# A change to a kernel

A Trainium2 kernel in raw Bass. Each change is traced through the code before it is run; then its result is given, and at the end why.

## The inputs

From the reference program:

~~~python
D_MODEL = 1024
BATCH = 1
SEQ = 1024
DEPTH = 2
CHUNK = 64
N_META = 16
Q_BLOCK = 128
HEAD_DIM = 64
DIFF_WIDTH = D_MODEL // 2
FOX_WIDTH = D_MODEL - DIFF_WIDTH
DIFF_HEADS = DIFF_WIDTH // (2 * HEAD_DIM)
FOX_HEADS = FOX_WIDTH // HEAD_DIM
ROT_DIM = HEAD_DIM // 4
ROPE_THETA = 500000.0
RMS_EPS = 1e-6
SUBLN_EPS = 1e-5
COL_SIZES = (DIFF_WIDTH, DIFF_WIDTH, DIFF_WIDTH, DIFF_WIDTH,
             FOX_WIDTH, FOX_WIDTH, FOX_WIDTH, FOX_HEADS, FOX_WIDTH)
D_IN = 4 * DIFF_WIDTH + 4 * FOX_WIDTH + FOX_HEADS
DEPTH_2 = 1
CTX_LEN = 256
GRID_W = 64
RET_W = D_MODEL // 2
RET_HEADS = 4
RET_HEAD_DIM = RET_W // RET_HEADS
FOURIER_W = D_MODEL - RET_W
FOURIER_GROUPS = 4
FOURIER_GROUP_DIM = FOURIER_W // FOURIER_GROUPS
MIX_W = RET_W + FOURIER_W
IN_W = 4 * RET_W + FOURIER_W
D_FF = ((8 * D_MODEL // 3 + 127) // 128) * 128
CONV_WIDTH = 3
CHUNK_2 = 128
ROPE_BASE = 10000.0
NORM_EPS = 1e-6
N_MOD = 6
_drawn_inputs = setup_inputs
def setup_inputs(seed=0):
    out = dict(first_inputs(seed))
    for name, value in second_inputs(seed + 1).items():
        if name != "x":
            out[name + "_2"] = value
    return out
def setup_inputs(seed=0):
    import zlib
    import numpy as np
    out = dict(_drawn_inputs(seed))
    spreads = {}
    factors = {'forget_bias': 3.333, 'subln_gain': 5.236, 'conv_b_2': 5.707}
    for name, (base, spread) in spreads.items():
        noise = np.random.default_rng([zlib.crc32(name.encode()), seed]).standard_normal(out[name].shape)
        drawn = base * np.exp(spread * noise) if base else spread * noise
        out[name] = __import__('jax').numpy.asarray(drawn.astype(out[name].dtype))
    for name, factor in factors.items():
        out[name] = (out[name] * factor).astype(out[name].dtype)
    return out
~~~

## The kernel

This version passes the check below. Parts that the changes do not touch are left out, as marked.

~~~python
from contextlib import ExitStack
import numpy as np
import concourse.bass as bass
from concourse import mybir
F32 = mybir.dt.float32
F32R = mybir.dt.float32r
ALU = mybir.AluOpType
ACT = mybir.ActivationFunctionType
AX = mybir.AxisListType
SEQ = 1024
NM = 16
L = SEQ + NM
D = 1024
KT = 8
CH = [(0, 352), (352, 344), (696, 344)]
CH2 = [(0, 512), (512, 512)]
LAM_INIT = [0.8 - 0.6 * float(np.exp(-0.3 * l)) for l in range(2)]
NEG = -1e30
DFF = 2816
FT = DFF // 128
# ... lines 21 to 24 left out
        self.sem, self.n, self.value = sem, 0, {}
    def mark(self, key, by=1):
        self.n += by
        assert self.value.setdefault(key, self.n) == self.n, key
        return self.sem, by
    def landed(self, key):
        return self.mark(key, 16)
    def at(self, key):
        return self.sem, self.value[key] if Count.strict else self.value.get(key, 1)
# ... lines 34 to 39 left out
class Banks:
    def __init__(self):
        self.freed = [None] * 8
        self.place = {}
# ... lines 44 to 46 left out
    def take(self, key, freed_by, among, but=None):
        return self.hold(key, freed_by, min((b for b in among if b != but), key=lambda b: self.taken[b]))
    def hold(self, key, freed_by, b):
        before, self.freed[b] = self.freed[b], freed_by
        self.place[key] = b
# ... lines 52 to 62 left out
def build(nc, A, S, O):
    ctx = ExitStack()
    with ctx:
# ... lines 66 to 68 left out
        def count(name):
            c = Count(ctx.enter_context(nc.semaphore(name)))
            counts.append(c)
            return c
        def f(x):
            return x.bitcast(F32)
        PS = ctx.enter_context(nc.psum_tensor("PS", [128, 8, 512], F32))
        PSf = PS[:, :, :].rearrange("p a b -> p (a b)")
        AH = sb("AH", [128, KT, L], F32R)
        AL = sb("AL", [128, KT, L], F32R)
# ... lines 79 to 83 left out
        SM = sb("SM", [128, 64])[:, :]
        COLS = sb("COLS", [128, 96])[:, :]
# ... lines 86 to 114 left out
        RSTD = SM[:, 8:26]
        G1 = SM[:, 30:54].rearrange("p (a k) -> p a k", a=3)
        LG = SM[:, 54:62]
        EPS = SM[:, 62:63]
        B1 = COLS[:, 32:56].rearrange("p (a k) -> p a k", a=3)
        SEL2 = COLS[:, 20:22]
        hs, os_, xs, ada, adap = S["hs"], S["os"], S["xs"], S["ada"], S["adap"]
# ... lines 122 to 130 left out
        at = [0]
        def carve(n):
            v = R[:, at[0]:at[0] + n]
            at[0] += n
            assert at[0] <= RW, at[0]
            return v
        def c3(a, b):
            return carve(a * b).rearrange("p (a b) -> p a b", a=a)
# ... lines 139 to 144 left out
        at[0] = 12704
# ... lines 146 to 150 left out
        at[0] = 19696
        FG = carve(1024)
        LAT = [[Vf[:, 0:1024], Vf[:, 1024:2048]], [TMP[:, 0:1024], FIN[:, 0:1024]]]
        at[0] = 0
# ... lines 155 to 160 left out
        at[0] = 4160
        CO, SI = carve(1024), carve(1024)
        Q2, K2h, OH = carve(1024), carve(1024), carve(1024)
        VM = c3(8, 128)
        at[0] += 64
        T1, T2b = c3(2, 512), c3(2, 512)
        KM = c3(8, 128)
        VZ = c3(8, 256)
        PV = c3(8, 256)
        QX = c3(2, 1024)
        SS = c3(8, 128)
        T3, T4 = c3(2, 512), c3(2, 512)
        at[0] = keep
        FTt = c3(4, 1024)
        CD = carve(256)
        MX = c3(8, 1024)
# ... lines 177 to 185 stand in the diff
        G = c3(FT, 1024)
        GAf, XLf, Jf, J2f = G[:, 8, :], G[:, 9:17, :], CU[:, 0, :], CU[:, 1, :]
        PLAN, WI = [], {}
        def weight(key, src, split=True):
            WI[key] = len(PLAN)
            PLAN.append((src, split))
        def ada_weight(i):
            c, kk = i // 2, i % 2
            weight(("ada", i), A["w_ada_2"][0][512 * kk:512 * kk + 512, 256 * c:256 * c + 256].rearrange("(k p) n -> p k n", p=128), False)
        def out_weights(name, w):
            for q in range(4):
                for kk in range(2):
                    weight((name, q, kk), w[512 * kk:512 * kk + 512, 256 * q:256 * q + 256]
# ... lines 199 to 252 left out
        def parts(l, g, bi):
            blk = BLOCKS[l][bi]
            tiles = [8] if blk == (8,) else [8] + list(range(blk[1] + 1))
# ... lines 256 to 426 left out
        tile_in = [count(f"tile_in{i}") for i in range(9)]
        squared, root, logged, rstd = count("squared"), count("root"), count("logged"), count("rstd")
        scaled, fill_tr, fill_hi, fill_lo, fill_tb = count("scaled"), count("fill_tr"), count("fill_hi"), count("fill_lo"), count("fill_tb")
        lat_hi = count("lat_hi")
        gemm_mm, proj_out = count("gemm_mm"), count("proj_out")
# ... lines 432 to 442 left out
        out_mm, out_added = count("out_mm"), count("out_added")
        tile_out = [count(f"tile_out{i}") for i in range(4)]
# ... lines 445 to 452 left out
        o_mm, oh_out, oh_sq, ms_mm, ms_v = count("o_mm"), count("oh_out"), count("oh_sq"), count("ms_mm"), count("ms_v")
        oh_v, oh_stored, tanh2, gate2 = count("oh_v"), count("oh_stored"), count("tanh2"), count("gate2")
        mx_in = count("mx_in")
# ... lines 456 to 462 stand in the diff
                                                                count("end_v"), count("out_done"))
        def stored(what, t):
            return tile_out[t // 2].at((what, t | 1))
        banks = Banks()
        ALL, FEW = range(8), (5, 6, 7)
# ... lines 468 to 470 left out
        def mm3(e, out, wh, wl, xh, xl, start, stop):
            mm(e, out, wh, xh, start, False)
            mm(e, out, wh, xl, False, False)
# ... lines 474 to 477 left out
        def bank(b):
            return PS[:, b, :]
        def tensor_fill(e, tag, tiles, freed_by):
            for gi in range(0, len(tiles), 4):
                for k in range(KT):
                    b, free = banks.take((tag, gi, k), [(freed_by, (tag, gi, k))], ALL)
                    for c, kk in free or ():
                        e.wait_ge(*c.at(kk))
                    o = 0
                    for i, x in enumerate(tiles[gi:gi + 4]):
                        if k == 0:
                            e.wait_ge(*scaled.at((tag, gi + i)))
                        r = x.shape[0]
                        m = tr(e, bank(b)[:, o:o + r], x[:, 128 * k:128 * k + 128])
# ... lines 492 to 502 stand in the diff
                    r = x.shape[0]
                    m = tr(e, bank(b)[:, 128 * i:128 * i + r], x[:, 128 * k:128 * k + 128])
                m.then_inc(*fill_tr.mark((l, p, k)))
        def tensor_chunk(e, w, key, c, n, freed_by, among, end):
            t = split_slot(w)
            wh = WH[:, t, :].rearrange("p (k m) -> p k m", k=KT)
            wl = WL[:, t, :].rearrange("p (k m) -> p k m", k=KT)
            b, free = banks.take(key, freed_by, among)
            for cc, kk in free or ():
                e.wait_ge(*cc.at(kk))
            e.wait_ge(*w_lo.at(w))
            for k in range(KT):
                m = mm3(e, bank(b)[:, 0:n], wh[:, k, :], wl[:, k, :], AH[:, k, c:c + n], AL[:, k, c:c + n], k == 0, k == KT - 1)
            m.then_inc(*gemm_mm.mark(key))
            if end:
                W_OVER[w] = (gemm_mm, key)
        def tensor_attention(e, l):
            at_work = [None]
            def turn_bank(key, freed_by):
                b, free = banks.take(key, [freed_by], FEW, at_work[0])
# ... lines 523 to 575 left out
            def step_scores(g, j):
# ... lines 577 to 582 left out
                for b in held:
                    _, free = banks.hold(("s", l, g, j), [(exped, (l, g, j, 1))], b)
# ... lines 585 to 615 left out
                for i in range(max(len(work[0]), len(work[1]))):
                    for m in (1, 0):
                        if i < len(work[m]):
                            q, k, a, b, first = work[m][i]
# ... lines 620 to 644 left out
            def step_av(g, bi):
# ... lines 646 to 655 left out
                tiles = [t for part in parts(l, g, bi) for t in part]
# ... lines 657 to 674 left out
        def tensor_out(e, name, tiles, first, freed_by, order=None, after=None, between=None, x=(AH, AL)):
            xh, xl = x
            nt = len(tiles)
            order = order or list(range((nt + 1) // 2))
            for q in range(4):
                held = []
                for p in range((nt + 1) // 2):
                    held.append(banks.take((name, q, p), [freed_by(q, p)], ALL))
                def part(kk, t):
                    w = WI[name, q, kk]
                    s = split_slot(w)
                    b, free = held[t // 2]
                    if kk == 0 and t % 2 == 0:
                        for c, k in free or ():
                            e.wait_ge(*c.at(k))
                    if t == 0 or q == 3:
                        e.wait_ge(*w_lo.at(w))
                    o = bank(b)[:, 256 * (t % 2):256 * (t % 2) + 256]
                    for k in range(4):
                        kt, wv = 4 * kk + k, slice(256 * k, 256 * k + 256)
                        if q == 0 and t == 0:
                            for c, y in first(kt):
                                e.wait_ge(*c.at(y))
                        m = mm3(e, o, xh[:, kt, tiles[t]:tiles[t] + 128], xl[:, kt, tiles[t]:tiles[t] + 128], WH[:, s, wv], WL[:, s, wv],
                                kt == 0 and t % 2 == 0, kt == 7)
                    if kk == 1 and (t % 2 == 1 or t == nt - 1):
                        m.then_inc(*out_mm.mark((name, q, t // 2)))
                    elif kk == 0 and t == nt - 1 and q < 3:
                        m.then_inc(*out_mm.mark((name, q, "half")))
                if q < 3:
                    for kk in range(2):
                        for t in range(nt):
                            part(kk, t)
                else:
                    for i, p in enumerate(order):
                        for kk in range(2):
                            for t in range(2 * p, min(2 * p + 2, nt)):
                                part(kk, t)
                        if after:
                            after(i, [b for b in ALL if b not in [held[x][0] for x in order[i + 1:]]])
                W_OVER[WI[name, q, 0]] = (out_mm, (name, q, "half") if q < 3 else (name, q, order[-1]))
                W_OVER[WI[name, q, 1]] = (out_mm, (name, q, (nt - 1) // 2 if q < 3 else order[-1]))
                if between:
                    between(q)
        def tensor_mod(e):
# ... lines 720 to 728 left out
            for i in range(4):
                s = (1, 1, 3, 3)[i]
                r, c = slice(32 * s, 32 * s + 18), 512 + 512 * (i % 2)
                b, free = banks.take(("gates", i), [(gates_v, i)], ALL)
# ... lines 733 to 736 left out
            tensor_norm_fill(e, "lat", 0)
            tensor_out(e, "ctx", [0, 128], lambda kt: [(fill_lo, ("ctx", 0, 7))] if kt == 0 else [], lambda q, p: (kvc_out, q),
                       between=lambda q: tensor_norm_fill(e, "lat", q + 1) if q < 3 else None, x=(CAH, CAL))
        def tensor_states(e):
            for h in range(4):
                b, free = banks.take(("kvc", h), [(sc_out, h)], ALL)
# ... lines 743 to 748 left out
        def tensor_mixer(e):
# ... lines 750 to 753 left out
                tensor_chunk(e, WI["mix", h, kind], key, c, n, freed, ALL, ci == 1)
            def turn(h, what, half, after, src):
                b, free = banks.take(("turn", h, what, half), [(turned, (h, what, half))], ALL)
# ... lines 757 to 770 left out
            for h in range(4):
# ... lines 772 to 776 left out
                for n in range(4):
                    b, free = banks.take(("kv", h, n), [(state, (h, "end"))], ALL)
# ... lines 779 to 786 left out
                for half in range(2):
                    b, free = banks.take(("ret", h, half), [(ss_v, (h, half))], ALL)
# ... lines 789 to 799 left out
                for half in range(2):
                    b, free = banks.take(("o", h, half), [(oh_sq, (h, half))], ALL)
# ... lines 802 to 816 left out
                for half in range(2):
                    b, free = banks.take(("ms", h, half), [(ms_v, (h, half))], ALL)
# ... lines 819 to 825 left out
        def tensor_fourier(e):
            def take(key, freed, among):
                b, free = banks.take(key, freed, among)
                for c, k in free or ():
                    e.wait_ge(*c.at(k))
                return b
# ... lines 832 to 875 left out
            for g in range(3):
                free = sorted((b for b in ALL if b not in list(even.values()) + list(odd.values())), key=lambda b: banks.taken[b])
                start_rows(g, free[:2])
                rows(0, g)
            last = columns(3, [b for b in ALL if b not in list(even.values()) + list(odd.values())])
# ... lines 881 to 886 left out
                middle(g)
            for j in (2, 3):
                for g in range(4):
# ... lines 890 to 901 stand in the diff
                    w = WI["down", half, k - k % 2]
                    s = split_slot(w)
                    ai = (FT * half + k) % 8
                    wv = slice(512 * (k % 2), 512 * (k % 2) + 512)
                    if t == 0:
                        e.wait_ge(*g_lo.at(FT * half + k))
                        e.wait_ge(*w_lo.at(w))
                    b, free = held[t]
                    if k == 0:
                        for c, x in free or ():
                            e.wait_ge(*c.at(x))
                    m = mm3(e, bank(b), AH[:, ai, 128 * t:128 * t + 128], AL[:, ai, 128 * t:128 * t + 128],
                            WH[:, s, wv], WL[:, s, wv], k == 0, k == FT - 1)
                    if k == FT - 1 or t == 7:
# ... lines 916 to 918 left out
                together = FT - 4 * half
                for k in range(together):
                    for t in range(8):
                        product(t, k)
# ... lines 923 to 928 stand in the diff
        PAIRS = [(0, 1), (2, 3), (4, 5), (6, 7), (8,)]
        PAIR_ORDER = [4, 0, 1, 2, 3]
        PAIR_AT = [(2 * 128 * p + NM, 256) for p in range(4)] + [(0, NM)]
        SCALED = [N_TILES, [Vf[:, 0:1024], Vf[:, 1024:2048], GT[:, 0:1024], FIN[:, 0:1024]] * 2 + [N_TILES[8]]]
        def tensor(e):
            banks.__init__()
            e.wait_ge(*const_in[0].at("all"))
# ... lines 936 to 938 left out
            tensor_out(e, ("out", 0), OUT_COLS[0], lambda kt: [(o_lo, (0, kt))], lambda q, p: (out_added, (("out", 0), q, p)),
                       PAIR_ORDER, lambda i, among: tensor_norm_fill(e, 1, PAIR_ORDER[i - 2], among) if i >= 2 else None)
            tensor_attention(e, 1)
            between = {0: lambda: tensor_mod(e), 1: lambda: tensor_fill(e, "ctx", XC, fill_tb)}
            tensor_out(e, ("out", 1), OUT_COLS[1], lambda kt: [(o_lo, (1, kt))], lambda q, p: (out_added, (("out", 1), q, p)),
                       between=lambda q: between[q]() if q in between else None)
# ... lines 945 to 952 stand in the diff
            def split_to(w):
                while done[0] < len(SPLITS) and SPLITS[done[0]] <= w:
                    v = SPLITS[done[0]]
                    s, t = slot32(v), split_slot(v)
                    if done[0] >= 2:
                        c, k = W_OVER.get(SPLITS[done[0] - 2], (w_lo, v))
                        e.wait_ge(*c.at(k))
                    e.wait_ge(*w_in[s].at(v))
                    e.activation(WH[:, t, :], W32[:, s, :], ACT.Copy).then_inc(*w_hi.mark(v))
                    done[0] += 1
            def statistics(tag, tiles, ready, cols, junk):
                r = 128
                for i, x in enumerate(tiles):
                    r = x.shape[0]
                    for c, k in ready(i):
                        e.wait_ge(*c.at(k))
                    if squared.n:
                        e.wait_ge(squared.sem, squared.n)
                    e.activation(junk[0:r, :], x, ACT.Square, accum_out=cols[0:r, i:i + 1]).then_inc(*squared.mark((tag, i)))
                e.wait_ge(*squared.at((tag, len(tiles) - 1)))
                e.activation(cols[0:r, :], cols[0:r, :], ACT.Sqrt, scale=1.0 / D, bias=EPS[0:r, :]).then_inc(*root.mark(tag))
            def fill(tag, tiles, gain, bias=None, tb=None):
                at_, n = 0, 0
                for gi in range(0, len(tiles), 4):
                    tot = sum(rows for rows, _ in tiles[gi:gi + 4])
                    c = tiles[gi][1]
                    for k in range(KT):
                        b = banks.place.get((tag, gi, k), 0)
                        e.wait_ge(*fill_tr.at((tag, gi, k)))
                        if bias is None:
                            e.activation(AH[:, k, c:c + tot], bank(b)[:, 0:tot], ACT.Copy, scale=gain(k)).then_inc(*fill_hi.mark((tag, gi, k)))
                        else:
                            if n >= 2:
                                e.wait_ge(*fill_lo.at((tag, gi, k - 2) if k >= 2 else (tag, gi - 4, k + 6)))
                            e.activation(tb[:, n % 2, 0:tot], bank(b)[:, 0:tot], ACT.Identity, scale=gain(k), bias=bias(k)).then_inc(
                                *fill_tb.mark((tag, gi, k)))
                            n += 1
            def norm_stats(l, p):
                def ready(i):
                    t = PAIRS[p][i]
                    return [(x_in[p], PAIRS[p][-1])] if l == 0 else [(out_added, (("out", 0), 3, t // 2))]
                t0, n = PAIRS[p][0], len(PAIRS[p])
# ... lines 995 to 1008 left out
            def attention(l):
# ... lines 1010 to 1038 left out
                def step_unit(g, kind, ci, k):
# ... lines 1040 to 1057 left out
                    if kind == "v" or g < 4:
                        if TMP_FREED[key]:
                            what, kk = TMP_FREED[key]
# ... lines 1061 to 1234 left out
            def fourier():
# ... lines 1236 to 1242 left out
                for g in range(4):
# ... lines 1244 to 1256 left out
                    e.activation(F5[:, g, :], SIGNS[:, 0:512], ACT.Copy, scale=FTt[:, g, 512:513]).then_inc(*fo_out.mark(("mid", g)))
                columns(3)
                e.wait_ge(*mx_in.at("all"))
                def hi(g, src):
                    e.activation(AH[:, g, 0:SEQ], src, ACT.Copy).then_inc(*y_hi.mark(g))
                for g in range(4):
                    hi(g, MX[:, g, :])
                split_to(WI["out2", 0, 0])
                for i in range(5):
                    if i < 4:
                        e.wait_ge(*dft_mm.at((3, i)))
                        e.activation(FTt[:, i, 0:512], bank(banks.place.get(("even", i), 0)), ACT.Copy).then_inc(*es.mark(i))
                    if i == 3:
                        split_to(WI["out2", 0, 1])
                    if i:
                        e.wait_ge(*y_v.at(i - 1))
# ... lines 1273 to 1310 stand in the diff
                            e.activation(TH[:, j % 2, :], CV[:, j % 2, :], ACT.Tanh, scale=0.5).then_inc(*th_a.mark(j))
                n = 0
                for half in range(2):
                    for k in range(FT):
                        if k % 2 == 0:
                            split_to(WI["down", half, k] + 1)
                        while n <= min(FT * half + k + 3, 2 * FT - 1):
                            kk = n % FT
                            if n == 0:
                                e.wait_ge(*gemm_mm.at(("up", FT - 1, 1, 1)))
                                e.wait_ge(*g_v.at((FT - 1, 1)))
                            if n >= 8:
                                p = n - 8
                                e.wait_ge(*down_mm.at((p // FT, p % FT, 7)))
                            e.activation(AH[:, n % 8, 0:SEQ], G[:, kk, :], ACT.Copy).then_inc(*g_hi.mark(n))
# ... lines 1326 to 1337 left out
                for t in range(8):
# ... lines 1339 to 1343 left out
                    e.wait_ge(*end_v.at(("sum", t)))
                    r = RSTD[:, t:t + 1]
                    e.activation(r, r, ACT.Sqrt, scale=1.0 / D, bias=EPS).then_inc(*root.mark(("end", t)))
            e.wait_ge(*const_in[0].at("all"))
# ... lines 1348 to 1357 left out
            ffn()
        def pt_evac(l, g, bi, part, pt, b):
            blk = BLOCKS[l][bi]
            if part[0] == 8:
                nq = NM if blk == (8,) else 256
                return PT[0:NM, pt, 8, 0:nq], bank(b)[0:NM, 0:nq]
# ... lines 1364 to 1370 stand in the diff
                while done[0] < len(SPLITS) and SPLITS[done[0]] <= w:
                    v = SPLITS[done[0]]
                    s, t = slot32(v), split_slot(v)
                    e.wait_ge(*w_hi.at(v))
                    e.tensor_tensor(WL[:, t, :], W32[:, s, :], f(WH[:, t, :]), ALU.subtract).then_inc(*w_lo.mark(v))
                    done[0] += 1
            def inverse(tag, cols, r=128):
                e.wait_ge(*root.at(tag))
                e.reciprocal(cols[0:r, :], cols[0:r, :]).then_inc(*rstd.mark(tag))
            def fill(tag, tiles, gain, tb=None, xh=AH, xl=AL):
                n = 0
                for gi in range(0, len(tiles), 4):
                    tot = sum(rows for rows, _ in tiles[gi:gi + 4])
                    c = tiles[gi][1]
                    for k in range(KT):
                        b = banks.place.get((tag, gi, k), 0)
                        hi, lo = xh[:, k, c:c + tot], xl[:, k, c:c + tot]
                        if tb is None:
                            e.wait_ge(*fill_hi.at((tag, gi, k)))
                            e.scalar_tensor_tensor(lo, bank(b)[:, 0:tot], gain(k), f(hi), ALU.mult, ALU.subtract).then_inc(*fill_lo.mark((tag, gi, k)))
                        else:
                            tv = tb[:, n % 2, 0:tot]
                            e.wait_ge(*fill_tb.at((tag, gi, k)))
                            e.tensor_copy(hi, tv).then_inc(*fill_hi.mark((tag, gi, k)))
                            e.wait_ge(*fill_hi.at((tag, gi, k)))
                            e.tensor_tensor(lo, tv, f(hi), ALU.subtract).then_inc(*fill_lo.mark((tag, gi, k)))
                            n += 1
            def norm_scale(l, p):
                t0, n = PAIRS[p][0], len(PAIRS[p])
# ... lines 1400 to 1476 left out
                        e.tensor_tensor_scan(a, u, z, 0.0, ALU.mult, ALU.add).then_inc(*ff.mark((l, "sum")))
# ... lines 1478 to 1659 left out
                    e.tensor_scalar(LAT[p % 2][i], HT[:, t, :], RSTD[:, 8 + t:9 + t], None, ALU.mult).then_inc(*scaled.mark(("lat", t)))
# ... lines 1661 to 1664 left out
                    e.tensor_tensor(AL[:, k, c:c + 256], TBc[:, k % 2, :], f(AH[:, k, c:c + 256]), ALU.subtract).then_inc(*fill_lo.mark(("lat", p, k)))
# ... lines 1666 to 1728 left out
            def mixer():
                def project(h, kind, ci):
# ... lines 1731 to 1737 left out
                    elif kind in "qk":
                        dst = (Q2 if kind == "q" else K2h)[:, c:c + n]
# ... lines 1740 to 1750 left out
                def turn(h, what, half):
# ... lines 1752 to 1758 left out
                    dst = (VM if what == "v" else KM)[:, 4 * half:4 * half + 4, :]
# ... lines 1760 to 1836 left out
            def fourier():
# ... lines 1838 to 1849 left out
                for g in range(4):
# ... lines 1851 to 1855 left out
                    e.tensor_tensor(FO[:, g, 1:512], a, b, ALU.subtract).then_inc(*folded.mark((g, "odd")))
# ... lines 1857 to 1860 left out
                for g in range(4):
                    lo(g, MX[:, g, :])
                gate_rows(GA, JF, 0)
                split_to(WI["out2", 0, 0])
                for i in range(5):
                    if i < 4:
                        y, o = FTt[:, i, :], bank(banks.place.get(("odd", i), 0))
# ... lines 1868 to 1871 left out
                        e.tensor_tensor(y[:, 1:512], y[:, 1:512], o[:, 1:512], ALU.subtract).then_inc(*y_v.mark(i))
                    if i == 3:
                        split_to(WI["out2", 0, 1])
                    if i:
# ... lines 1876 to 1919 stand in the diff
                    e.wait_ge(*g_v.at((j, 0)))
                    e.wait_ge(*conv_v.at((j, 1, 1)))
                    if j == 0:
                        for t in range(8):
                            e.wait_ge(*stored("x1", t))
                    e.scalar_tensor_tensor(G[:, j, :], va, 0.5, vb, ALU.mult, ALU.mult).then_inc(*g_v.mark((j, 1)))
                n = 0
                for half in range(2):
                    for k in range(FT):
                        if k % 2 == 0:
                            split_to(WI["down", half, k] + 1)
                        while n <= min(FT * half + k + 3, 2 * FT - 1):
                            kk = n % FT
                            e.wait_ge(*g_hi.at(n))
                            e.tensor_tensor(AL[:, n % 8, 0:SEQ], G[:, kk, :], f(AH[:, n % 8, 0:SEQ]), ALU.subtract).then_inc(*g_lo.mark(n))
                            n += 1
                        if half and k == 12:
                            gate_rows(GAf, J2f, 1)
                            e.wait_ge(*ga_v.at(1))
# ... lines 1939 to 1941 left out
                            e.tensor_tensor(G[:, t, 0:512], F_OUT[t], GAf[:, 0:512], ALU.mult).then_inc(*end_v.mark(("first", t)))
# ... lines 1943 to 1950 left out
                    e.tensor_tensor(r, r, RSTD[:, 8 + t:9 + t], ALU.add).then_inc(*end_v.mark(("sum", t)))
# ... lines 1952 to 1957 left out
                    e.scalar_tensor_tensor(XLf[:, t, :], G[:, t, :], r, XLf[:, t, :], ALU.mult, ALU.add).then_inc(*end_v.mark(("add", t)))
# ... lines 1959 to 1968 left out
        def gpsimd(e):
# ... lines 1970 to 2036 left out
            e.dma_start(FG, A["k_fg"]).then_inc(*fg_in.landed(0))
# ... lines 2038 to 2041 left out
            e.dma_start(DEC, A["k_dec"]).then_inc(*dec_in.landed(0))
            for t in range(8):
                e.wait_ge(*fg_mul.at(t))
                e.dma_start(xs[128 * t:128 * t + 128, :], HT[:, t, :]).then_inc(*tile_out[t // 2].landed(("x0", t)))
            for p in range(4):
                for k in range(KT):
                    e.wait_ge(*fill_tb.at(("lat", p, k)))
                    e.tensor_copy(AH[:, k, 256 * p:256 * p + 256], TBc[:, k % 2, :]).then_inc(*lat_hi.mark((p, k)))
            e.wait_ge(*out_mm.at(("ctx", 3, 0)))
            e.dma_start(CO, A["k_cos2"]).then_inc(*rope2_in.landed(0))
            e.dma_start(SI, A["k_sin2"]).then_inc(*rope2_in.landed("all"))
            for h in range(4):
                e.wait_ge(*oh_v.at((h, 1)))
                e.dma_start(os_[h][:, 0:SEQ], OH).then_inc(*oh_stored.landed(h))
# ... lines 2056 to 2062 stand in the diff
            gate_rows(GA, JF, 0)
# ... lines 2064 to 2077 stand in the diff
            for t in range(8):
                e.dma_start(XLf[:, t, :], xs[128 * t:128 * t + 128, :]).then_inc(*tile_in[t].landed("res"))
        def sync(e):
            def load(w):
# ... lines 2082 to 2084 left out
            e.dma_start(ident, A["k_ident"]).then_inc(*const_in[0].landed(0))
            e.dma_start(COLS[:, 0:32], A["k_cols"]).then_inc(*const_in[0].landed("all"))
            e.dma_start(HM[0:NM, :], A["meta_tokens"]).then_inc(*x_in[4].landed(8))
            for t in range(8):
                e.dma_start(HT[:, t, :], A["x"][0][128 * t:128 * t + 128, :]).then_inc(*x_in[t // 2].landed(t))
                if t in (3, 5):
                    load((t - 3) // 2)
            e.dma_start(cosT, A["k_cos"]).then_inc(*tab_in.landed(0))
            e.dma_start(sinT, A["k_sin"]).then_inc(*tab_in.landed(1))
            e.dma_start(rotm, A["k_rot"]).then_inc(*tab_in.landed("all"))
            e.dma_start(MASKF, A["k_mask"]).then_inc(*const_in[1].landed(0))
            e.dma_start(SELF, A["k_sel"]).then_inc(*const_in[1].landed("all"))
# ... lines 2097 to 2220 left out
def kernel(**inputs):
# ... lines 2222 to 2225 left out
    A = {n: nc.dram_tensor(f"in_{n}", a.shape, mybir.dt.from_np(a.dtype), kind="ExternalInput").ap()
         for n, a in arrays.items()}
    S = {n: nc.dram_tensor(f"s_{n}", s, F32, kind="Internal").ap() for n, s in SCRATCH.items()}
# ... lines 2229 to 2232 left out
~~~

## The check

Each version is built for the chip and then run in the instruction-level simulator with its race detector on. The run must end, and the outputs must be finite and agree with the reference within bounds. A version can fail by a data race, a semaphore race, a deadlock, NaN or inf, wrong values, a read of memory that it has not written, or a refusal by the build. The simulator fills memory that was never written with NaN and refuses most reads of bytes that still belong to an earlier tile. The race detector takes semaphore waits and drains, with what follows from them, as order. Queue order serves between TensorE's matmuls and transposes, except in the row-tile case below; on another engine it does not order a compute instruction's write after an earlier compute instruction's read, whatever the distance. It also counts as data races, when nothing orders them, two engines on one PSUM bank and 32-partition quadrant, reads included; two matmuls from different row tiles of one tiling mode into one bank and quadrant; and two Pool instructions in which different Q7 cores both read or both write the same 16 partitions, the cores being counted from each operand's start partition. A wait on an engine's compute instruction covers its earlier compute instructions. Most reads of SBUF or PSUM bytes last written under another tensor's name are refused, padding included.

## Change 1, to the kernel above

~~~diff
--- before.py
+++ after.py
@@ -177,9 +177,11 @@
         GA = carve(1024)
         XL = c3(4, 1024)
         JF = carve(1024)
-        TBf = c3(2, 512)
+        TBf = c3(4, 256)
         FO, F5 = c3(4, 512), c3(4, 512)
-        SIGNS = carve(514)
+        SIGNS = carve(516)
+        SQ = c3(8, 4)
+        JQ = F5[:, 0, 0:256]
         at[0] = 0
         CW = carve(4 * 44).rearrange("p (a b) -> p a b", a=4)
         CV, CU, TH = c3(2, 1024), c3(2, 1024), c3(2, 1024)
@@ -456,7 +458,7 @@
         folded, es, y_v = count("folded"), count("es"), count("y_v")
         ga_in, cd_in, ga_v, fo_out = count("ga_in"), count("cd_in"), count("ga_v"), count("fo_out")
         cd_mm, cd_hi, cd_lo, dft_mm, y_hi, y_lo = count("cd_mm"), count("cd_hi"), count("cd_lo"), count("dft_mm"), count("y_hi"), count("y_lo")
-        mix_act, mix_dve, mix_v = count("mix_act"), count("mix_dve"), count("mix_v")
+        mix_sq, mix_dve, mix_v = count("mix_sq"), count("mix_dve"), count("mix_v")
         cw_in, conv_a, conv_v, th_a, g_v = count("cw_in"), count("conv_a"), count("conv_v"), count("th_a"), count("g_v")
         g_hi, g_lo = count("g_hi"), count("g_lo")
         down_mm, down_act, down_dve, end_sq, end_v, out_done = (count("down_mm"), count("down_act"), count("down_dve"), count("end_sq"),
@@ -492,11 +494,11 @@
                         o += r
                     m.then_inc(*fill_tr.mark((tag, gi, k)))
         def tensor_norm_fill(e, l, p, among=range(8)):
-            tiles = LAT[p % 2] if l == "lat" else [SCALED[l][t] for t in PAIRS[p]]
+            tiles = LAT[p % 2] if l == "lat" else [FFN_TILES[t] for t in PAIRS[p]] if l == "ffn" else [SCALED[l][t] for t in PAIRS[p]]
             for t in PAIRS[p]:
                 e.wait_ge(*scaled.at((l, t)))
             for k in range(KT):
-                b, free = banks.take((l, p, k), [(fill_tb if l == "lat" else fill_lo, (l, p, k))], among)
+                b, free = banks.take((l, p, k), [(fill_lo if l in (0, 1) else fill_tb, (l, p, k))], among)
                 for c, kk in free or ():
                     e.wait_ge(*c.at(kk))
                 for i, x in enumerate(tiles):
@@ -890,12 +892,18 @@
                     rows(j, g)
             def first(kt):
                 return [(y_lo, kt)]
-            tensor_out(e, "out2", [128 * t for t in range(8)], first, lambda q, p: (mix_act if p % 2 else mix_dve, (q, p)))
+            tensor_out(e, "out2", [128 * t for t in range(8)], first, lambda q, p: (mix_dve, (q, p)),
+                       after=lambda i, among: tensor_norm_fill(e, "ffn", 0, among) if i == 2 else None)
+            tensor_norm_fill(e, "ffn", 1)
         def tensor_ffn(e):
             for j in range(FT):
-                for ab in range(2):
-                    for ci, (c, n) in enumerate(CH2):
-                        tensor_chunk(e, WI["up", j, ab], ("up", j, ab, ci), c, n, [(conv_v, (j, ab, ci))], ALL, ci == 1)
+                for ab, ci in UP_ORDER[j]:
+                    c, n = CH2[ci]
+                    if j == 0 and ab == 0:
+                        e.wait_ge(*fill_lo.at(("ffn", 2 * ci + 1, 7)))
+                    tensor_chunk(e, WI["up", j, ab], ("up", j, ab, ci), c, n, [(conv_v, (j, ab, ci))], ALL, ci == 1)
+                    if j == 0 and ci == 0:
+                        tensor_norm_fill(e, "ffn", 2 + ab)
             for half in range(2):
                 held = [banks.take(("down", half, t), [(down_act if t % 2 else down_dve, t)] if half == 0 else None, ALL) for t in range(8)]
                 def product(t, k):
@@ -923,6 +931,8 @@
                 for t in range(8):
                     for k in range(together, FT):
                         product(t, k)
+        FFN_TILES = [(FTt if t < 4 else XL)[:, t % 4, :] for t in range(8)]
+        UP_ORDER = [[(0, 0), (1, 0), (0, 1), (1, 1)] if j == 0 else [(0, 0), (0, 1), (1, 0), (1, 1)] for j in range(FT)]
         N_TILES = [HT[:, t, :] for t in range(8)] + [HM[0:NM, :]]
         FIN_CH = [CH, [(NM, 352), (NM + 352, 336), (NM + 688, 336)]]
         OUT_COLS = [[NM + 128 * t for t in range(8)] + [0], [NM + 128 * t for t in range(8)]]
@@ -945,8 +955,6 @@
             tensor_ctx(e)
             tensor_mixer(e)
             tensor_fourier(e)
-            tensor_fill(e, "ffn", [(FTt if t < 4 else XL)[:, t % 4, :] for t in range(8)], fill_tb)
-            e.wait_ge(*fill_lo.at(("ffn", 4, 7)))
             tensor_ffn(e)
         def scalar(e):
             done = [0]
@@ -1273,38 +1281,69 @@
                         hi(3 + i, FTt[:, i - 1, :])
                 for q in range(4):
                     for kk in range(2):
-                        split_to(WI["out2", q, kk] + 1)
-                    for p in range(4):
-                        if p % 2:
-                            b = banks.place.get(("out2", q, p), 0)
-                            e.wait_ge(*out_mm.at(("out2", q, p)))
-                            if q == 0:
-                                e.wait_ge(*y_lo.at(7))
-                            e.activation(MX[:, 2 * p:2 * p + 2, 256 * q:256 * q + 256], bank(b).rearrange("p (a b) -> p a b", a=2), ACT.Copy).then_inc(
-                                *mix_act.mark((q, p)))
-                def ready(t):
-                    return [(mix_act if t // 2 % 2 else mix_dve, (3, t // 2)), (ga_v, 0)]
-                for t0 in (0, 4):
-                    statistics(("mix", t0), [MX[:, t, :] for t in range(t0, t0 + 4)], lambda i: ready(t0 + i), RSTD[:, t0:t0 + 4], JF)
-                    statistics(("mix2", t0), [MX[:, t, :] for t in range(t0, t0 + 4)], lambda i: [(mix_v, ("add", t0 + i))], RSTD[:, 8 + t0:12 + t0], JF)
-                fill("ffn", [(128, 128 * t) for t in range(8)], lambda k: G1[:, 2, k:k + 1], lambda k: B1[:, 2, k:k + 1], TBf)
+                        split_to(WI["out2", q, kk] + ((q, kk) < (3, 1)))
+                    for p in range(4 if q < 3 else 0):
+                        mix_squares(q, p)
+                def mix_root(p):
+                    e.wait_ge(*mix_v.at(("sum", p)))
+                    r = RSTD[:, 2 * p:2 * p + 2]
+                    e.activation(r, r, ACT.Sqrt, scale=1.0 / D, bias=EPS).then_inc(*root.mark(("mix", p)))
+                def sum_stats(p):
+                    statistics(("mix2", p), [MX[:, t, :] for t in PAIRS[p]], lambda i: [(mix_v, ("add", PAIRS[p][i]))], RSTD[:, 8 + 2 * p:10 + 2 * p], JF)
+                mix_squares(3, 0)
+                mix_root(0)
+                sum_stats(0)
+                mix_squares(3, 1)
+                mix_root(1)
+                mix_squares(3, 2)
+                sum_stats(1)
+                mix_root(2)
+                ffn_fill(0)
+                mix_squares(3, 3)
+                split_to(WI["up", 0, 0])
+                ffn_fill(1)
+                split_to(WI["up", 0, 1])
+                sum_stats(2)
+                mix_root(3)
+                sum_stats(3)
+                ffn_fill(2)
+            def mix_squares(q, p):
+                b = banks.place.get(("out2", q, p), 0)
+                e.wait_ge(*out_mm.at(("out2", q, p)))
+                if q == 0 and p == 0:
+                    e.wait_ge(*y_lo.at(7))
+                for i in range(2):
+                    if mix_sq.n:
+                        e.wait_ge(mix_sq.sem, mix_sq.n)
+                    e.activation(JQ, bank(b)[:, 256 * i:256 * i + 256], ACT.Square, accum_out=SQ[:, 2 * p + i, q:q + 1]).then_inc(
+                        *mix_sq.mark((q, p) if i else (q, p, 0)))
+            def ffn_fill(p):
+                for k in range(KT):
+                    n = 8 * p + k
+                    b = banks.place.get(("ffn", p, k), 0)
+                    e.wait_ge(*fill_tr.at(("ffn", p, k)))
+                    if n >= 4:
+                        e.wait_ge(*fill_lo.at(("ffn", (n - 4) // 8, (n - 4) % 8)))
+                    e.activation(TBf[:, n % 4, :], bank(b)[:, 0:256], ACT.Identity, scale=G1[:, 2, k:k + 1], bias=B1[:, 2, k:k + 1]).then_inc(
+                        *fill_tb.mark(("ffn", p, k)))
             def ffn():
-                for c, k in FFN_BEGIN:
-                    e.wait_ge(*c.at(k))
                 e.wait_ge(*cw_in.at(0))
                 for j in range(FT):
-                    for ab in range(2):
-                        split_to(WI["up", j, ab] + 1)
+                    for ab, ci in UP_ORDER[j]:
+                        if ci == 0 if j else (ab, ci) == (1, 1):
+                            split_to(WI["up", j, ab] + 1)
                         dst = (CV if ab == 0 else CU)[:, j % 2, :]
                         jj = FT * ab + j
-                        for ci, (c, n) in enumerate(CH2):
-                            b = banks.place.get(("up", j, ab, ci), 0)
-                            e.wait_ge(*gemm_mm.at(("up", j, ab, ci)))
-                            if ab == 0 and ci == 0 and j >= 2:
-                                e.wait_ge(*g_v.at((j - 2, 1)))
-                            e.activation(dst[:, c:c + n], bank(b), ACT.Identity, scale=CW[:, 1, jj:jj + 1], bias=CW[:, 3, jj:jj + 1]).then_inc(
-                                *conv_a.mark((j, ab, ci)))
-                        if ab == 0:
+                        c, n = CH2[ci]
+                        b = banks.place.get(("up", j, ab, ci), 0)
+                        e.wait_ge(*gemm_mm.at(("up", j, ab, ci)))
+                        if ab == 0 and ci == 0 and j >= 2:
+                            e.wait_ge(*g_v.at((j - 2, 1)))
+                        e.activation(dst[:, c:c + n], bank(b), ACT.Identity, scale=CW[:, 1, jj:jj + 1], bias=CW[:, 3, jj:jj + 1]).then_inc(
+                            *conv_a.mark((j, ab, ci)))
+                        if j == 0 and (ab, ci) == (1, 0):
+                            ffn_fill(3)
+                        if (ab, ci) == (0, 1):
                             e.wait_ge(*conv_v.at((j, 0, 1)))
                             if j >= 2:
                                 e.wait_ge(*g_v.at((j - 2, 0)))
@@ -1364,7 +1403,6 @@
             return PT[:, pt, part[0]:part[0] + 2, :].rearrange("p a b -> p (a b)"), bank(b)
         F_OUT = [(CV if t < 4 else TH)[:, (t // 2) % 2, 512 * (t % 2):512 * (t % 2) + 512] for t in range(8)]
         FOU_BEGIN = [(ms_mm, (3, 1)), (oh_v, (3, 1)), (oh_stored, 3), (o_mm, (3, 1))]
-        FFN_BEGIN = [(fill_tr, ("ffn", 4, 7)), (fill_lo, ("ffn", 4, 7)), (scaled, ("ffn", 7))]
         def vector(e):
             done = [0]
             def split_to(w):
@@ -1876,44 +1914,76 @@
                         lo(3 + i, FTt[:, i - 1, :])
                 for q in range(4):
                     for kk in range(2):
-                        split_to(WI["out2", q, kk] + 1)
-                    for p in range(0, 4, 2):
-                        b = banks.place.get(("out2", q, p), 0)
-                        e.wait_ge(*out_mm.at(("out2", q, p)))
-                        e.tensor_copy(MX[:, 2 * p:2 * p + 2, 256 * q:256 * q + 256], bank(b).rearrange("p (a b) -> p a b", a=2)).then_inc(*mix_dve.mark((q, p)))
-                for t0 in (0, 4):
-                    inverse(("mix", t0), RSTD[:, t0:t0 + 4])
-                    e.wait_ge(*rstd.at(("mix", t0)))
-                    for t in range(t0, t0 + 4):
+                        split_to(WI["out2", q, kk] + ((q, kk) < (3, 1)))
+                    for p in range(4 if q < 3 else 0):
+                        mix_evict(q, p)
+                def mix_sum(p):
+                    mix_evict(3, p)
+                    e.tensor_reduce(RSTD[:, 2 * p:2 * p + 2], SQ[:, 2 * p:2 * p + 2, :], AX.X, ALU.add).then_inc(*mix_v.mark(("sum", p)))
+                def mix_add(p):
+                    inverse(("mix", p), RSTD[:, 2 * p:2 * p + 2])
+                    e.wait_ge(*rstd.at(("mix", p)))
+                    e.wait_ge(*mix_dve.at((3, p)))
+                    for t in PAIRS[p]:
                         x = MX[:, t, :]
-                        e.scalar_tensor_tensor(x, x, RSTD[:, t:t + 1], GA, ALU.mult, ALU.mult).then_inc(*mix_v.mark(("gate", t)))
-                        e.wait_ge(*mix_v.at(("gate", t)))
                         e.wait_ge(*tile_in[t].at("xl"))
-                        e.tensor_tensor(x, x, XL[:, t % 4, :], ALU.add).then_inc(*mix_v.mark(("add", t)))
-                    inverse(("mix2", t0), RSTD[:, 8 + t0:12 + t0])
-                    e.wait_ge(*rstd.at(("mix2", t0)))
-                    for t in range(t0, t0 + 4):
-                        e.tensor_scalar((FTt if t < 4 else XL)[:, t % 4, :], MX[:, t, :], RSTD[:, 8 + t:9 + t], None, ALU.mult).then_inc(*scaled.mark(("ffn", t)))
-                fill("ffn", [(128, 128 * t) for t in range(8)], None, TBf)
+                        e.scalar_tensor_tensor(x, x, RSTD[:, t:t + 1], XL[:, t % 4, :], ALU.mult, ALU.add).then_inc(*mix_v.mark(("add", t)))
+                def mix_scale(p):
+                    inverse(("mix2", p), RSTD[:, 8 + 2 * p:10 + 2 * p])
+                    e.wait_ge(*rstd.at(("mix2", p)))
+                    for t in PAIRS[p]:
+                        e.tensor_scalar(FFN_TILES[t], MX[:, t, :], RSTD[:, 8 + t:9 + t], None, ALU.mult).then_inc(*scaled.mark(("ffn", t)))
+                mix_sum(0)
+                mix_add(0)
+                mix_scale(0)
+                mix_sum(1)
+                mix_add(1)
+                mix_sum(2)
+                mix_scale(1)
+                ffn_fill(0)
+                mix_add(2)
+                mix_sum(3)
+                split_to(WI["up", 0, 0])
+                ffn_fill(1)
+                split_to(WI["up", 0, 1])
+                mix_scale(2)
+                mix_add(3)
+                mix_scale(3)
+                ffn_fill(2)
+            def mix_evict(q, p):
+                b = banks.place.get(("out2", q, p), 0)
+                ga = GA[:, 256 * q:256 * q + 256].unsqueeze(1).broadcast_to([128, 2, 256])
+                e.wait_ge(*mix_sq.at((q, p)))
+                if q == 0 and p == 0:
+                    e.wait_ge(*ga_v.at(0))
+                e.tensor_tensor(MX[:, 2 * p:2 * p + 2, 256 * q:256 * q + 256], bank(b).rearrange("p (a b) -> p a b", a=2), ga, ALU.mult).then_inc(
+                    *mix_dve.mark((q, p)))
+            def ffn_fill(p):
+                for k in range(KT):
+                    e.wait_ge(*lat_hi.at(("ffn", p, k)))
+                    c = 256 * p
+                    e.tensor_tensor(AL[:, k, c:c + 256], TBf[:, (8 * p + k) % 4, :], f(AH[:, k, c:c + 256]), ALU.subtract).then_inc(
+                        *fill_lo.mark(("ffn", p, k)))
             def ffn():
-                for c, k in FFN_BEGIN:
-                    e.wait_ge(*c.at(k))
                 e.wait_ge(*cw_in.at(0))
                 for j in range(FT):
-                    for ab in range(2):
-                        split_to(WI["up", j, ab] + 1)
+                    for ab, ci in UP_ORDER[j]:
+                        if ci == 0 if j else (ab, ci) == (1, 1):
+                            split_to(WI["up", j, ab] + 1)
+                        if j == 0 and (ab, ci) == (1, 0):
+                            ffn_fill(3)
                         dst = (CV if ab == 0 else CU)[:, j % 2, :]
                         jj = FT * ab + j
-                        for ci, (c, n) in enumerate(CH2):
-                            b = banks.place.get(("up", j, ab, ci), 0)
-                            d3 = dst[:, c:c + n].rearrange("p (r t) -> p r t", t=64)
-                            o3 = bank(b).rearrange("p (r t) -> p r t", t=64)
-                            e.wait_ge(*conv_a.at((j, ab, ci)))
-                            e.scalar_tensor_tensor(d3[:, :, 1:64], o3[:, :, 0:63], CW[:, 0, jj:jj + 1], d3[:, :, 1:64], ALU.mult, ALU.add).then_inc(
-                                *conv_v.mark((j, ab, ci, 0)))
-                            e.wait_ge(*conv_v.at((j, ab, ci, 0)))
-                            e.scalar_tensor_tensor(d3[:, :, 0:63], o3[:, :, 1:64], CW[:, 2, jj:jj + 1], d3[:, :, 0:63], ALU.mult, ALU.add).then_inc(
-                                *conv_v.mark((j, ab, ci)))
+                        c, n = CH2[ci]
+                        b = banks.place.get(("up", j, ab, ci), 0)
+                        d3 = dst[:, c:c + n].rearrange("p (r t) -> p r t", t=64)
+                        o3 = bank(b).rearrange("p (r t) -> p r t", t=64)
+                        e.wait_ge(*conv_a.at((j, ab, ci)))
+                        e.scalar_tensor_tensor(d3[:, :, 1:64], o3[:, :, 0:63], CW[:, 0, jj:jj + 1], d3[:, :, 1:64], ALU.mult, ALU.add).then_inc(
+                            *conv_v.mark((j, ab, ci, 0)))
+                        e.wait_ge(*conv_v.at((j, ab, ci, 0)))
+                        e.scalar_tensor_tensor(d3[:, :, 0:63], o3[:, :, 1:64], CW[:, 2, jj:jj + 1], d3[:, :, 0:63], ALU.mult, ALU.add).then_inc(
+                            *conv_v.mark((j, ab, ci)))
                     va, vb = CV[:, j % 2, :], CU[:, j % 2, :]
                     e.wait_ge(*th_a.at(j))
                     e.scalar_tensor_tensor(va, TH[:, j % 2, :], 1.0, va, ALU.add, ALU.mult).then_inc(*g_v.mark((j, 0)))
@@ -2056,7 +2126,8 @@
             for c, k in FOU_BEGIN:
                 e.wait_ge(*c.at(k))
             e.dma_start(CD, A["k_cd"]).then_inc(*cd_in.landed(0))
-            e.dma_start(SIGNS, A["k_signs"]).then_inc(*cd_in.landed("all"))
+            e.dma_start(CW, A["k_conv"].rearrange("p (a b) -> p a b", a=4)).then_inc(*cw_in.landed(0))
+            e.dma_start(SIGNS[:, 0:514], A["k_signs"]).then_inc(*cd_in.landed("all"))
             for g in range(4):
                 e.dma_start(MX[:, g, :], os_[g][:, 0:SEQ]).then_inc(*mx_in.landed("all" if g == 3 else g))
             e.wait_ge(*gates_out.at(0))
@@ -2064,14 +2135,24 @@
             e.wait_ge(*dft_mm.at((3, 3)))
             for t in range(4):
                 e.dma_start(XL[:, t, :], xs[128 * t:128 * t + 128, :]).then_inc(*tile_in[t].landed("xl"))
-            for t in range(8):
-                e.wait_ge(*mix_v.at(("add", t)))
-                if t < 4:
-                    e.dma_start(XL[:, t, :], xs[128 * t + 512:128 * t + 640, :]).then_inc(*tile_in[t + 4].landed("xl"))
-                e.dma_start(xs[128 * t:128 * t + 128, :], MX[:, t, :]).then_inc(*tile_out[t // 2].landed(("x1", t)))
-            for c, k in FFN_BEGIN:
-                e.wait_ge(*c.at(k))
-            e.dma_start(CW, A["k_conv"].rearrange("p (a b) -> p a b", a=4)).then_inc(*cw_in.landed(0))
+            def residual(p):
+                for t in PAIRS[p]:
+                    e.wait_ge(*mix_v.at(("add", t)))
+                    if t < 4:
+                        e.dma_start(XL[:, t, :], xs[128 * t + 512:128 * t + 640, :]).then_inc(*tile_in[t + 4].landed("xl"))
+                    e.dma_start(xs[128 * t:128 * t + 128, :], MX[:, t, :]).then_inc(*tile_out[t // 2].landed(("x1", t)))
+            def ffn_fill(p):
+                for k in range(KT):
+                    e.wait_ge(*fill_tb.at(("ffn", p, k)))
+                    e.tensor_copy(AH[:, k, 256 * p:256 * p + 256], TBf[:, (8 * p + k) % 4, :]).then_inc(*lat_hi.mark(("ffn", p, k)))
+            residual(0)
+            residual(1)
+            ffn_fill(0)
+            residual(2)
+            ffn_fill(1)
+            residual(3)
+            ffn_fill(2)
+            ffn_fill(3)
             e.wait_ge(*g_lo.at(FT + 8))
             gate_rows(GAf, J2f, 1)
             e.wait_ge(*g_lo.at(FT + 16))
~~~

### Trace

1. Hunks in order.
   - Carving: `TBf` becomes 4x256 (still 1024 words), `SIGNS` grows 514 to 516, `SQ` adds 32 words, and `JQ` aliases `F5[:, 0, 0:256]`.
   - Counts: `mix_act` is replaced by `mix_sq`.
   - `tensor_norm_fill`: gains the "ffn" tag, with banks freed by `fill_tb`.
   - `tensor_fourier`: all out2 banks are freed by `mix_dve`; ffn fill 0 runs after pair 2 of q=3, and fill 1 after the projection.
   - `tensor_ffn`: `UP_ORDER`, with fills 2 and 3 placed between chunks of j=0.
   - `tensor`: the old whole ffn fill and its `fill_lo` wait go.
   - `scalar`: squares from PSUM, per-pair roots and statistics, `ffn_fill(0..2)`, then `ffn_fill(3)` inside `ffn()`.
   - `FFN_BEGIN` is removed.
   - `vector`: gated eviction, sums, per-pair scaling, fills.
   - `gpsimd`: early `CW` load, `residual`, and the copies into `AH`.

2. Space. The growth is 34 words. The FFN view ends at 176 + 3*2048 + 22*1024 = 28848 words. The Fourier view now needs keep + 24356. The value of `keep` is in left-out lines; the growth is 136 bytes a partition, so no finding.

3. Does the squares' junk `JQ` overwrite a live `F5`? `mix_squares(0, 0)` waits `out_mm` of ("out2",0,0). A wait on a TensorE instruction covers its earlier ones, so the DFT reads of `F5` are over. Successive junk writes are chained by `e.wait_ge(mix_sq.sem, mix_sq.n)`. Closed.

4. PSUM for out2. Scalar squares both halves and marks (q,p). Vector waits `mix_sq.at((q, p))`, then multiplies by `GA` and marks `mix_dve`, which frees the bank. One PSUM input and one SBUF input is legal on VectorE. The readers never overlap. Closed.

5. Statistics. `SQ[:, 2p+i, q]` is complete after `mix_sq` (3,p). The reduce takes [128,2,4] to [128,2] and marks ("sum",p); scalar waits it, applies Sqrt, and the reciprocal waits `root`. The result is gated raw value * rstd + `XL`, the same algebra as before. `mix_add` waits `mix_dve.at((3, p))` and `tile_in`. Closed.

6. Is `AH` overwritten while out2 reads it? Fill 0 writes columns 0:256. At q=3 pair 0 has finished before `after(2, ...)`, and `fill_tr` follows those matmuls on the queue. Fill 1 is issued after the whole projection. Closed.

7. `XL` tiles 4..7 are reused as scaled tiles. `mix_scale(2)` writes `XL[:,0]` after vector's own read in `mix_add(2)`. Scalar waits `mix_v` ("add",4) for the mix2 square, and vector then waits `root`. That orders write after read. Closed.

8. `CW` is now loaded at R[0:176] right after `FOU_BEGIN`. What occupies R[0:keep] during the Fourier part is in left-out lines, so nothing can be asserted.

9. Do the waits for fills 0 and 1 close?
   - Tensor fill 0 picks among 7 banks (pair 3's is excluded) and may need `mix_dve` (3,2).
   - Vector reaches that in `mix_sum(2)`, which needs `mix_sq` (3,2). Scalar issues it after `mix_root(1)`, which needs sum 1 only.
   - Scalar `ffn_fill(0)` follows `mix_root(2)`. Pool has done residuals 0 and 1.
   - Pair 3 then runs, scalar squares it, and vector evicts it in `mix_sum(3)`.
   - Fill 1 needs scaled 2 and 3, already made by `mix_scale(1)`.
   
   No cycle here.

10. Splits. `split_to(WI["up",0,0])` waits `W_OVER` of out2 (3,0), that is `out_mm` (3,3). Scalar reaches it after `mix_squares(3, 3)`. up(0,1) follows the same way. Tensor chunk ("up",0,0,0) then waits `fill_lo` ("ffn",1,7), which vector's `ffn_fill(1)` gives. Closed.

11. Fill 2. After chunk ("up",0,0,0) tensor runs `tensor_norm_fill(e, "ffn", 2 + ab)` with the default `among=range(8)`: eight takes, k=0..7. `take` chooses `min(... key=lambda b: self.taken[b])`. The line updating `taken` is left out; the name, and the Fourier code sorting unused banks by the same key, indicate order of taking. Call the chunk's bank X, the newest. Its `freed` entry is `(conv_v, (0, 0, 0))`. Takes k=0..6 use the seven other banks, each then newer than X. Take k=7 gets X. Were `taken` a balanced use count, eight takes after X would also come back to X. Tensor therefore waits `conv_v` (0,0,0) before the transposes of k=7 and `fill_tr` ("ffn",2,7).

12. Can `conv_v` (0,0,0) arrive first? Vector marks it in `ffn()`, after `e.wait_ge(*conv_a.at((j, ab, ci)))`. Scalar marks `conv_a` (0,0,0) in its own `ffn()`. But scalar's `fourier()` ends with `ffn_fill(2)`, whose k=7 trip waits `fill_tr.at(("ffn", 2, 7))`. The cycle is: tensor k=7 -> `conv_v` (0,0,0) -> `conv_a` (0,0,0) -> scalar past `ffn_fill(2)` -> `fill_tr` ("ffn",2,7) -> tensor k=7. Vector closes it a second way: its `ffn_fill(2)` waits `lat_hi` (2,7), which pool gives only after `fill_tb` (2,7). No other increment of `conv_v` exists before this point.

13. Does fill 3 show the same pattern? Scalar does the convolution of (1,0) before `ffn_fill(3)`, but vector runs `ffn_fill(3)` before `conv_v` (0,1,0). The eighth take of fill 3 gets the bank of ("up",0,1,0) and waits that mark, while vector waits `lat_hi` (3,7). A second cycle stands behind the first.

14. The rest of the FFN. `UP_ORDER` for j>=1 keeps the old order, and `if ci == 0 if j else (ab, ci) == (1, 1)` splits up(1,0) after `gemm_mm` (0,0,1), which precedes it on tensor. `G[:, 0]` still waits for the x1 stores. No further fault.

15. Weighing. Data order, statistics and values trace clean as far as printed. The cycle of step 12 is fixed by program order and does not depend on timing, given eight banks rotated by `taken`. The only uncertainty is the hidden update of that field. The forecast is a hang in the second half of the hand-over to the FFN, with tensor, scalar, vector and pool all waiting at fill 2, k=7.

Verdict before the run: it deadlocks (chance of passing: 14 in 100).

### Result

The version deadlocked.

~~~text
DeadlockException: Deadlock detected!
simulate(): machine quiescent with 19 timeline(s) still parked — deadlock:
  core 0 I-16058: parked on SemWait { wait: SyncWait { sync_type: semaphore, id: 243, ant_name: Some("conv_v"), wait_mode: sem_ge_imm, wait_value: Some(2), wait_reg: None }, receive_overhead_ns: 29 }
  core 0 I-22749: parked on SemWait { wait: SyncWait { sync_type: semaphore, id: 137, ant_name: Some("fill_tr"), wait_mode: sem_ge_imm, wait_value: Some(144), wait_reg: None }, receive_overhead_ns: 4 }
  core 0 I-28592: parked on SemWait { wait: SyncWait { sync_type: semaphore, id: 141, ant_name: Some("lat_hi"), wait_mode: sem_ge_imm, wait_value: Some(56), wait_reg: None }, receive_overhead_ns: 7 }
  core 0 I-29760: parked on SemWait { wait: SyncWait { sync_type: semaphore, id: 111, ant_name: Some("w_lo"), wait_mode: sem_ge_imm, wait_value: Some(125), wait_reg: None }, receive_overhead_ns: 0 }
  core 0 I-30421: parked on SemWait { wait: SyncWait { sync_type: semaphore, id: 140, ant_name: Some("fill_tb"), wait_mode: sem_ge_imm, wait_value: Some(64), wait_reg: None }, receive_overhead_ns: 35 }
[cut]
~~~

## Trying a fix

Steps 11 to 13 found this. `conv_v` 2 is mark (0,0,0), wanted by fill 2's eighth take; `fill_tr` 144, `lat_hi` 56 and `fill_tb` 64 await ("ffn",2,7). Each fill must avoid its preceding chunk's bank, which also cures fill 3. The tail is cut.

~~~diff
--- before.py
+++ after.py
@@ -904,5 +904,5 @@
                     tensor_chunk(e, WI["up", j, ab], ("up", j, ab, ci), c, n, [(conv_v, (j, ab, ci))], ALL, ci == 1)
                     if j == 0 and ci == 0:
-                        tensor_norm_fill(e, "ffn", 2 + ab)
+                        tensor_norm_fill(e, "ffn", 2 + ab, [b for b in ALL if b != banks.place["up", 0, ab, 0]])
             for half in range(2):
                 held = [banks.take(("down", half, t), [(down_act if t % 2 else down_dve, t)] if half == 0 else None, ALL) for t in range(8)]
~~~

Fill 2 now rotates over seven banks, and its eighth take waits an earlier `fill_tb`, which scalar gives. Fill 3 leaves out the bank of ("up",0,1,0); it may wait `conv_v` (0,0,0), which vector gives before `ffn_fill(3)`. The later chunks wait only marks made after the fills end. No space or count changes. The remaining risk is a race the hang hid, chiefly the early `CW` load over hidden Fourier carving, so passing is likely but not sure. Chance of passing: 82 in 100.

The patched version passed the check.

The pass confirms that the exclusion removes the cycle and that no other fault shows in the check; the patched version was not run on a chip. The patch cures the fault and keeps both fills between the chunks. It gives up one bank of eight in each, so k=7 waits for the release of a bank used within the fill. With `taken` in order of taking, two sentences of the try are off: the chunk `("up", 0, 1, 0)` itself takes the first chunk's bank and waits `conv_v` (0,0,0), so fill 3 does not, and a later chunk can wait a `fill_tb` mark given within fill 3. Neither wait closes a cycle, because both marks are given without it. Another place to mend, not tried, is to issue scalar's and vector's work on the chunk before each fill ahead of their wait for that fill's last take; for fill 3 that moves vector's work on `("up", 0, 1, 0)` before `ffn_fill(3)`. The exclusion at fill 3 was not tested alone.

## Why change 1 failed

The code sets the rule: an engine must not wait on a mark that lies behind its own unissued work. Before the change the whole ffn fill and its `fill_lo` wait preceded the first up chunk, so no fill could need a bank that a chunk held. The parked waits are real semaphore waits, so a chip would hang too (not run); the Trainium skill's page "Debugging Trainium Hangs" lists unsatisfiable waits as a cause.

The trace in hindsight. Steps 11 and 12 decided it, and they hold. Step 11 rested on the left-out update of `taken`; the parked `conv_v` wait settles that a take of fill 2 did return to the chunk's bank. Step 8 (`CW` over R[0:176]) and the `keep` part of step 2 rested on left-out lines; the patched version keeps both and passes, which settles them for the check. Step 13's second cycle at fill 3 was never reached in the failing run; in the patched version the same list, with `ab` = 1, excludes the bank of `("up", 0, 1, 0)`.

To carry over. When a group of bank takes is moved between a producer's chunk and its consumer, count the takes against the banks and check that the consumers issue each wrapped bank's release before they wait for the take that reuses the bank, or for anything behind it. A release given within the group ahead of that wait, as `fill_tb` is here, is safe.
